# A change to a kernel

A Trainium2 kernel in Tile. Each change is traced through the code before it is run; then its result is given, and at the end why.

## The inputs

From the reference program:

~~~python
D_MODEL = 1024
BATCH = 1
SEQ = 512
DEPTH = 2
S5_WIDTH = D_MODEL // 2
S5_GROUP = 16
S5_GROUPS = S5_WIDTH // S5_GROUP
S5_STATE = 64
DT_MIN = 1e-3
DT_MAX = 1e-1
SB_WIDTH = D_MODEL - S5_WIDTH
SB_HEAD_DIM = 64
SB_HEADS = SB_WIDTH // SB_HEAD_DIM
SB_BLOCK = 128
EVEN_IN = S5_WIDTH + 3 * SB_WIDTH
CONV_WIDTH = D_MODEL
CONV_SIZE = 31
FFN_HIDDEN = 4 * D_MODEL
N_EVEN = (DEPTH + 1) // 2
N_ODD = DEPTH // 2
DEEPNORM_ALPHA = (2 * DEPTH) ** 0.25
DEEPNORM_BETA = (8 * DEPTH) ** -0.25
LN_EPS = 1e-5
kernel_name = "s5_stickbreak_conformer_deepnorm_hybrid"
~~~

The reference program's inputs, by name, type and shape:

~~~text
x: float32 [1, 512, 1024]
ln1_g: float32 [2, 1024]
ln1_b: float32 [2, 1024]
ln2_g: float32 [2, 1024]
ln2_b: float32 [2, 1024]
ffn_w1: float32 [2, 1024, 4096]
ffn_b1: float32 [2, 4096]
ffn_w2: float32 [2, 4096, 1024]
ffn_b2: float32 [2, 1024]
mix_w_in: float32 [1, 1024, 2048]
mix_b_in: float32 [1, 2048]
s5_lambda_re: float32 [1, 32, 64]
s5_lambda_im: float32 [1, 32, 64]
s5_log_dt: float32 [1, 32]
s5_b_re: float32 [1, 32, 64, 16]
s5_b_im: float32 [1, 32, 64, 16]
s5_c_re: float32 [1, 32, 16, 64]
s5_c_im: float32 [1, 32, 16, 64]
s5_d: float32 [1, 512]
s5_w_glu: float32 [1, 512, 1024]
s5_b_glu: float32 [1, 1024]
mix_w_out: float32 [1, 1024, 1024]
mix_b_out: float32 [1, 1024]
conv_w_pw1: float32 [1, 1024, 2048]
conv_b_pw1: float32 [1, 2048]
conv_w_dw: float32 [1, 31, 1024]
conv_b_dw: float32 [1, 1024]
conv_ln_g: float32 [1, 1024]
conv_ln_b: float32 [1, 1024]
conv_w_pw2: float32 [1, 1024, 1024]
conv_b_pw2: float32 [1, 1024]
~~~

## The kernel

This version passes the check below. Parts that the changes do not touch are left out, as marked.

~~~python
import math
from contextlib import ExitStack
import concourse.bass as bass
import concourse.tile as tile
from concourse import mybir
from concourse.masks import make_identity
from concourse._compat import with_exitstack
F32 = mybir.dt.float32
F32R = mybir.dt.float32r
I32 = mybir.dt.int32
AF = mybir.ActivationFunctionType
ALU = mybir.AluOpType
PSUM = bass.MemoryType.PSUM
P = 128
T = 512
H = 256
D = 1024
KT = D // P
ALPHA = 4.0 ** 0.25
EPS = 1e-5
MAGIC = 12582912.0
MASKED = -1e9
LOG2E = 1.4426950408889634
LN2HI = 0.693359375
LN2LO = -2.12194440e-4
INV2PI = 0.15915494309189535
C1 = 6.28125
C2 = 0.0019350051879882812
C3 = 3.0199159819e-07
TWOPI = 6.2831850
# ... lines 31 to 39 stand in the diff
NB = 6
NSLOT = 4
LEAD = 6
TOGETHER = {'fl1': 2}
LN_ON_V = "abcd"
ONE_SUM = "bd"
KEEP_FROM = 8
AHEAD = (5, 4)
FJ = 3
BEFORE = (1, 3, 1, 2)
MIX_BUFS = (3, 4, 1, 3, 3)
WARM = 24
QK_BUFS = (2, 2, 1, 1)
SP_BUFS = {"A": 1, "B": 2, "C": 2}
TABLES_FIRST = (0, 1, 2, 3)
ORDER = "q0 k0 v0 G0 s0 a0sB a0sC a0t q1 k1 y0 a0wB0 a0wC0 a0wC1 a0wB1 a0sA a0vC r G1 s1 a0wA0 v1 a0wA1 a0vB a1sC a1sB y1 q2 a0vA a1wC0 a1wC1 e0 G2 a1sA s2 k2 a1wB0 a0e a1t v2 a1wB1 a1vC y2 a1vB e1 a1wA0 a2sB a1wA1 q3 a1vA a1e e2 G3 a2sC s3 k3 a2wB1 a2t a2wC0 a2wC1 a2vC a2sA a2wB0 R y3 e3 v3 a3sC a2wA0 a2vB a2wA1 a3sB l0 a2vA a2e a3wC0 a3wC1 l1 a3t a3sA a3wB1 l2 l3 a3wA0 a3vC a3wB0 a3wA1 o0 o1 o2 o3 o4 o5 a3vB a3vA a3e o6 o7".split()
class Weights:
    def __init__(self, tc, ahead):
        self.tc, self.nc, self.ahead = tc, tc.nc, ahead
        self.slots, self.units, self.raw, self.urgent, self.fence, self.hold = [], [], None, True, None, False
        self.done, self.got, self.chunk, self.ready, self.kept = 0, 0, {}, {}, {}
        self.turn, self.quads, self.base = None, {}, 0
    def add_slots(self, pool, n):
        self.slots += [(pool, len(self.slots) + i) for i in range(n)]
    def fetch(self, i):
        key, src, nk, ncol, off, width = self.units[i]
        if key not in self.chunk:
            tag, bufs = (f"quad{i % 2}{i // 2 % 2}", 1) if key[0] == "f21" else ("raw", 2)
            pool = self.quad if key[0] == "f21" else self.raw
            self.chunk[key] = pool.tile([P, nk, width], F32, tag=tag, name=f"raw{i}", bufs=bufs)
            self.nc.sync.dma_start(self.chunk[key], src)
# ... lines 71 to 76 left out
    def _prep(self, n):
        nc = self.nc
        while self.done < min(n, len(self.units)):
            key, src, nk, ncol, off, width = self.units[self.done]
# ... lines 81 to 83 left out
            if key[0] == "split":
                w = tuple(pool.tile([P, nk, ncol], F32R, tag=f"w{x}{s}", name=f"w{x}{self.done}", bufs=1) for x in ("hi", "lo"))
                for x, d in zip(w, self.kept[key[1]]):
# ... lines 87 to 90 left out
            if key[0] == "quad":
                raw = self.operand(*key[1:])
            else:
                self.fetch(self.done)
                raw = self.chunk[key][:, :, off : off + ncol]
            hi = pool.tile([P, nk, ncol], F32R, tag=f"whi{s}", name=f"whi{self.done}", bufs=1)
            lo = pool.tile([P, nk, ncol], F32R, tag=f"wlo{s}", name=f"wlo{self.done}", bufs=1)
            if key[0] == "q":
                i0 = nc.scalar.mul(hi, raw, 0.125).ins
                i1 = nc.vector.scalar_tensor_tensor(lo, raw, 0.125, hi.bitcast(F32), op0=ALU.mult, op1=ALU.subtract).ins
            else:
                i0 = nc.scalar.copy(hi, raw).ins
                i1 = nc.vector.tensor_sub(lo, raw, hi.bitcast(F32)).ins
# ... lines 104 to 108 left out
    def load_quads(self, blk, w2, k0, nb):
        src = w2[k0 * P : (k0 + nb) * P].rearrange("(k e p) (f n) -> e f p k n", e=2, p=P, f=2)
        q = self.quads[blk] = {}
        for e, f in ((0, 0), (1, 0), (0, 1), (1, 1)):
            q[e, f] = self.quad.tile([P, nb // 2, T], F32, tag=f"quad{e}{f}", name=f"quad{blk}{e}{f}", bufs=1)
            self.nc.sync.dma_start(q[e, f], src[e, f])
    def operand(self, blk, i):
# ... lines 116 to 119 left out
        elif i == 6:
            sub(b11, b22, b11)
        elif i == 7:
            sub(b12, b22, b12)
        elif i == 4:
            sub(b21, b21, b11)
        return {1: b11, 2: b21, 5: b11, 6: b11, 3: b22, 7: b12, 4: b21}[i]
    def keep(self, i):
        w = self.next()
        self.kept[i] = tuple(self.tc.dram_tile([P, *w[0].shape[1:]], F32, name=f"kept{x}{i}") for x in "hl")
        for x, d in zip(w, self.kept[i]):
# ... lines 131 to 140 left out
def units_of(name, w, k0, nk, cols, width):
    ncol = 1024 // nk
    out = []
    for c in cols:
        base = c // width * width
        src = w[k0 * P : (k0 + nk) * P, base : base + width].rearrange("(k p) n -> p k n", p=P)
        out.append(((name, k0, base), src, nk, ncol, c - base, width))
# ... lines 148 to 152 left out
class Act:
    def __init__(self, tc):
        self.tc, self.nc, self.cur, self.load, self.run = tc, tc.nc, None, None, []
    def __call__(self, out, in_, func, **kw):
# ... lines 157 to 159 left out
        if want != self.cur:
            load = self.nc.scalar.preload_act_table_set(want).ins
            for name in self.run:
                self.tc.add_manual_dep(load, name, NOSYNC, reason="table set")
            self.cur, self.load, self.run = want, load, []
        ins = self.nc.scalar.activation(out, in_, func, **kw).ins
        self.tc.add_manual_dep(ins, self.load.name, NOSYNC, reason="table set")
        self.run.append(ins.name)
@with_exitstack
def kernel_body(ctx: ExitStack, tc: tile.TileContext, a: dict, out: bass.AP):
    nc = tc.nc
    act = Act(tc)
    V, S, G, PE = nc.vector, nc.scalar, nc.gpsimd, nc.tensor
# ... lines 173 to 176 left out
    def page(name, dt=F32R):
        return pgp.tile([P, T], dt, tag="pg", name=name, bufs=24)
    X = [const([P, T], f"X{j}") for j in range(KT)]
    ident = const([P, P], "ident")
    make_identity(nc, ident)
    cf = page("cf", F32)[:, :P]
# ... lines 183 to 186 left out
    V.memset(ones, 1.0 / D)
    V.memset(cf, -1.0)
    V.tensor_copy(negs, cf)
    G.affine_select(cf, cf, pattern=[[-1, P]], compare_op=ALU.is_ge, fill=0.0, base=0, channel_multiplier=1)
    V.tensor_copy(tri, cf)
    S.mul(never, ident, -MASKED)
    cb = const([P, 2], "cb")
    V.memset(cb[:, 0:1], EPS)
    V.memset(cb[:, 1:2], math.pi / 2)
    eps_c, hpi_c = cb[:, 0:1], cb[:, 1:2]
    vecs = ["s5_b_glu", "mix_b_out", "ln1_g", "ln1_b", "ln2_g", "ln2_b", "ffn_b1", "ffn_b2",
            "conv_b_pw1", "conv_b_dw", "conv_ln_g", "conv_ln_b", "conv_b_pw2"]
# ... lines 199 to 205 left out
    def pv(n, i):
        if n == "mix_b_in":
            return PB[:, i : i + 1]
        return PV[:, vrow[n] + i : vrow[n] + i + 1]
    def split(hi, lo, src):
        i0 = S.copy(hi, src).ins
        i1 = V.tensor_sub(lo, src, hi.bitcast(F32)).ins
        return i0.name, i1.name
    def gemm(ps, w, ksl, xs, c0, c1, start=True, stop=True):
        hi, lo = w
        n = len(xs)
        for k in range(n):
            xh, xl = xs[k]
            for i, (u, v) in enumerate(((hi, xh), (hi, xl), (lo, xh))):
                ins = PE.matmul(ps[:, c0:c1], u[:, k, ksl], v[:, c0:c1], start=start and k == 0 and i == 0,
# ... lines 221 to 223 left out
    wpool = wst.enter_context(tc.tile_pool(name="mw", bufs=1))
# ... lines 225 to 227 left out
    s5 = mix.enter_context(tc.tile_pool(name="s5", bufs=1))
    w_in, w_glu, w_out = a["mix_w_in"][0], a["s5_w_glu"][0], a["mix_w_out"][0]
    units = units_of("u", w_in, 0, 8, range(0, 512, 128), 128)
    for o in ORDER:
        if o[0] in "qkv":
            units += units_of(o[0], w_in, 0, 8, [512 * "-qkv".index(o[0]) + 128 * int(o[1])], 128)
        elif o in ("l0", "l2"):
            units += units_of("glu", w_glu, 0, 4, [128 * int(o[1])], 256)
            units += units_of("glu", w_glu, 0, 4, [512 + 128 * int(o[1])], 256)
        elif o in ("o0", "o2", "o4", "o6"):
            units += units_of("mo", w_out, 0, 4, [128 * int(o[1])], 256)
    units += units_of("mo", w_out, 4, 4, range(0, 2 * H, 256), 256)
# ... lines 240 to 260 left out
    W.raw, W.units = s5, units
# ... lines 262 to 291 left out
        ps = (mm if j % 2 else s5ps)(f"xT{j}")
# ... lines 293 to 325 left out
        V.tensor_scalar(o, x, s1, s2, op0=op0, op1=op1)
        return o
    def tt(o, x, y, op):
        V.tensor_tensor(o, x, y, op=op)
        return o
    def stt(o, x, s, y, op0, op1):
        V.scalar_tensor_tensor(o, x, s, y, op0=op0, op1=op1)
        return o
    def exps(x):
# ... lines 335 to 343 left out
        p2 = ki.bitcast(F32)
# ... lines 345 to 357 left out
    act(sn, th, AF.Sin, scale=0.5)
    act(ab, th, AF.Abs)
    act(cs, ab, AF.Sin, bias=hpi_c, scale=-0.5)
# ... lines 361 to 364 left out
    d2, t2 = small(), small()
# ... lines 366 to 432 left out
        V.tensor_tensor(fa, fa, fr, op=ALU.subtract)
        V.tensor_tensor(fa, fa, fb, op=ALU.add)
        ts(fr, fa, MAGIC, MAGIC, ALU.add, ALU.subtract)
        V.tensor_tensor(fa, fa, fr, op=ALU.subtract)
        tc_, ts_ = spage(f"tc{q}", "tabc", 4), spage(f"ts{q}", "tabs", 4)
        act(ts_, fa, AF.Sin, scale=TWOPI)
        act(fb, fa, AF.Abs)
        act(tc_, fb, AF.Sin, bias=hpi_c, scale=-TWOPI)
# ... lines 441 to 451 left out
    def halves(o, op, neg=False):
        def f(x, y):
            for h in range(2):
                hp = slice(h * 64, h * 64 + 64)
# ... lines 456 to 491 left out
    def s5_states(q):
# ... lines 493 to 500 left out
        m1, m2, m3, m4 = (spage(f"m{k}{q}") for k in range(4))
# ... lines 502 to 508 left out
        G.affine_select(dk, q4(r4, q).unsqueeze(2).broadcast_to([P, 4, P]), pattern=[[0, 4], [1, P]],
                        compare_op=ALU.is_gt, fill=0.0, base=0, channel_multiplier=0)
        flat = lambda x: x.rearrange("p r c -> p (r c)")
        V.tensor_tensor_scan(flat(m2), flat(dk), flat(m1), 0.0, op0=ALU.mult, op1=ALU.add)
        V.tensor_tensor_scan(flat(m4), flat(dk), flat(m3), 0.0, op0=ALU.mult, op1=ALU.add)
        n1, n2 = spage(f"n1{q}"), spage(f"n2{q}")
# ... lines 515 to 520 left out
    def s5_outputs(q):
# ... lines 522 to 527 left out
        for r in range(4):
            stt(U[:, 4 * q + r], U[:, 4 * q + r], DD[:, 4 * q + r : 4 * q + r + 1], yp[:, r * P : (r + 1) * P], ALU.mult, ALU.add)
        vv.append(U[:, 4 * q : 4 * q + 4])
    proj_last = []
    Cd = s5.tile([P, 2, 16, 16], F32, tag="Cd", name="Cd")
    def c_states(last):
        with tc.issue_after(last):
            for i in range(2):
                cp = zz(f"cp{i}")
                for b in range(4):
                    PE.transpose(cp[:, b * P : (b + 1) * P], Craw[i][:, b, :], ident)
                cv = cp.rearrange("p (r g q) -> p r g q", g=2, q=16)
                for h in range(2):
                    hp = slice(h * 64, h * 64 + 64)
                    V.tensor_copy(Cd[hp, i], cv[hp, :, h, :])
    def in_proj(tile_i, name):
        w = W.next()
        ps = mm(name)
        proj_last[:] = [gemm(ps, w, slice(0, P), xs, 0, T)]
        return ps, pv("mix_b_in", tile_i)
    Ud = [tc.dram_tile([P, T], F32, name=f"Ud{j}") for j in range(4)]
    for j in range(4):
        ps, b = in_proj(j, f"u{j}") if j else (u0, pv("mix_b_in", 0))
# ... lines 551 to 553 left out
        act(up.rearrange("p (t c) -> p c t", t=4), ps.rearrange("p (c t) -> p c t", t=4), AF.Identity, bias=b)
# ... lines 555 to 558 left out
    def rows_to_columns():
        rows = s5.tile([P, 2, P], F32, tag="sp", name="rows", bufs=6)
        G.memset(rows, 0.0)
        for n in vecs:
            src = a[n].rearrange("a (r f) -> (a r) f", f=P)
            r0, m = vrow[n], a[n].shape[0] * a[n].shape[1] // P
            done = 0
            while done < m:
                half, at = divmod(r0 + done, P)
                c = min(m - done, P - at)
                nc.sync.dma_start(rows[at : at + c, half, :], src[done : done + c])
                done += c
        rows_part.append(rows)
    rows_part = []
    def columns():
        rows, pvp = rows_part[0], mm("pvp")
        for i in range(2):
            PE.transpose(pvp[:, i * P : (i + 1) * P], rows[:, i, :], ident)
        V.tensor_copy(PV, pvp[:, :nrow])
    def projected(n, p):
        s = "qkv".index(n)
        ps, b = in_proj(4 + 4 * s + p, f"{n}{p}")
        t_ = att.tile([P, T], F32, tag=n, name=f"{n}{p}", bufs=QK_BUFS[s])
        act(t_, ps, AF.Identity, bias=b if s else bq8[:, p : p + 1])
        return t_
    cat = [None] * KT
    def attention(p):
        made = {}
        def turned(_):
            vps = mm(f"vt{p}")
            v_ = hq[f"v{p}"]
            for b in range(4):
                PE.transpose(vps[:, b * P : (b + 1) * P], v_[:, b * P : (b + 1) * P], ident)
            vt = made["vt"] = att.tile([P, 4, P], F32, tag="vt", name=f"vt{p}", bufs=QK_BUFS[3])
            S.copy(vt, vps.rearrange("p (b c) -> p b c", b=4))
        groups = {}
        for h in range(2):
            groups[f"A{h}"] = ((h, 0, 0),)
            groups[f"B{h}"] = ((h, 1, 0), (h, 3, 384))
            groups[f"C{h}"] = ((h, 2, 0),)
        at = {(h, kb): (g, o) for g, bl in groups.items() for h, kb, o in bl}
        zs, sps, ws_, summed = {}, {}, {}, [0, 0]
        def scores(c):
# ... lines 602 to 604 left out
            for pair in zip(groups[c + "0"], groups[c + "1"]):
                for h, kb, o in pair:
                    R = slice(64 * h, 64 * h + 64)
                    PE.matmul(zs[f"{c}{h}"][:, o : o + T - P * kb], k_[R, P * kb : P * kb + P], q_[R, P * kb :],
                              start=o == 0, stop=True, skip_group_check=True)
            for pair in zip(groups[c + "0"], groups[c + "1"]):
                for h, _, o in pair:
                    PE.matmul(zs[f"{c}{h}"][:, o : o + P], never, tri, start=False, stop=True, skip_group_check=True)
            for h in range(2):
                softened(f"{c}{h}")
        def softened(g):
            n = H if g[0] == "C" else T
# ... lines 617 to 619 left out
            act(sp, sp, AF.Exp, scale=-1.0)
            act(sp, sp, AF.Ln, bias=1.0)
            stt(sp, z, 0.0, sp, ALU.max, ALU.add)
            hi = att.tile([P, n], F32R, tag=f"sh{g[0]}", name=f"sh{p}{g}", bufs=SP_BUFS[g[0]])
            lo = att.tile([P, n], F32R, tag=f"sl{g[0]}", name=f"sl{p}{g}", bufs=SP_BUFS[g[0]])
            split(hi, lo, sp)
            sps[g] = (hi, lo)
        def weigh(g):
            for h, kb, o in groups[g]:
                for k2 in range(3, kb - 1, -1):
                    g2, o2 = at[h, k2]
                    n = T - P * k2
                    for i in range(2):
                        PE.matmul(zs[g][:, o + P * (k2 - kb) : o + P * (k2 - kb) + n], tri if k2 == kb else negs,
                                  sps[g2][i][:, o2 : o2 + n], start=False, stop=k2 == kb and i == 1, skip_group_check=True)
            n = H if g[0] == "C" else T
# ... lines 636 to 638 left out
        def values(c):
            if "av" not in made:
                made["av"] = psum("av", f"av{p}", MIX_BUFS[2])
            for (_, kb, o), _ in zip(groups[c + "0"], groups[c + "1"]):
                for h in range(2):
                    R = slice(64 * h, 64 * h + 64)
                    summed[h] += 1
                    PE.matmul(made["av"][R, P * kb :], made["vt"][:, kb, R], ws_[f"{c}{h}"][:, o : o + T - P * kb],
                              start=summed[h] == 1, stop=summed[h] == 4, skip_group_check=True)
        def closed(_):
            ch, cl = page(f"ch{p}"), page(f"cl{p}")
            split(ch, cl, made["av"])
# ... lines 651 to 654 left out
    def gelu(q):
        g1 = spage(f"g1{q}")
        act(g1, vv[q], AF.Square)
        ts(g1, g1, GELU_A, 1.0, ALU.mult, ALU.add)
        tt(g1, g1, vv[q], ALU.mult)
        act(g1, g1, AF.Tanh, scale=GELU_C)
        stt(g1, g1, 1.0, vv[q], ALU.add, ALU.mult)
        for t in range(4):
            nc.sync.dma_start(Yd[q].rearrange("(r f) (t c) -> t f r c", r=4, t=4)[t], g1[32 * t : 32 * t + 32])
        yf = att.tile([P, T], F32, tag="wt", name=f"yf{q}", bufs=MIX_BUFS[4])
        nc.sync.dma_start(yf, Yd[q])
        yh, yl = page(f"yh{q}"), page(f"yl{q}")
        act(yh, yf, AF.Copy, scale=0.5)
        stt(yl, yf, 0.5, yh.bitcast(F32), ALU.mult, ALU.subtract)
        ys.append((yh, yl))
    glu_ws = []
    def glu(m):
# ... lines 672 to 674 left out
        sl = slice(m % 2 * P, (m % 2 + 1) * P)
# ... lines 676 to 679 left out
        act(sg, pg_, AF.Sigmoid, bias=pv("s5_b_glu", 4 + m))
        o = spage(f"go{m}").rearrange("p r c -> p (r c)")
        stt(sg, pv_, pv("s5_b_glu", m), sg, ALU.add, ALU.mult)
        V.tensor_copy(o.rearrange("p (c t) -> p t c", t=4), sg.rearrange("p (t c) -> p t c", t=4))
        ch, cl = page(f"gh{m}"), page(f"gl{m}")
        split(ch, cl, o)
        cat[m] = (ch, cl)
    mo_w = []
    def mixed(j):
        if j % 2 == 0:
            mo_w[:] = [W.next()]
        ps = mm(f"acmo0{j}")
        gemm(ps, mo_w[0], slice(j % 2 * P, (j % 2 + 1) * P), cat[0:4], 0, T)
        stt(X[j], X[j], ALPHA, ps, ALU.mult, ALU.add)
    hq, heads = {}, {}
    def mixer_step(o):
# ... lines 696 to 698 left out
        elif k == "a":
# ... lines 700 to 704 left out
    before, traced = None, nc.cur_bb.bb.instructions
    for o in ORDER:
        at = len(traced)
        if o in "rR":
            (columns if o == "R" else rows_to_columns)()
        else:
            mixer_step(o)
        for ins in traced[at:]:
            if ins.engine == PE.engine:
                if before:
                    tc.add_manual_dep(ins, before, NOSYNC, reason="order of the mixer")
                before = ins.name
    def accum(nps, xk, name, ncol, first=True, cols=((0, T),), keep=lambda j: ()):
        nj = ncol // P
        ws = []
        for c0, c1 in cols:
            for j in range(KT):
                if len(ws) <= j // nj:
                    ws.append(W.next())
                ps = nps(f"ac{name}{c0}{j}")
                gemm(ps, ws[j // nj], slice((j % nj) * P, (j % nj + 1) * P), xk, c0, c1)
                x = X[j][:, c0:c1]
                if first:
                    stt(x, x, ALPHA, ps[:, c0:c1], ALU.mult, ALU.add)
                else:
                    tt(x, x, ps[:, c0:c1], ALU.add)
                for k in keep(j):
                    W.keep(k)
    mix.close()
    wp2 = wst.enter_context(tc.tile_pool(name="w2", bufs=1))
    hst = ExitStack()
    hid = hst.enter_context(tc.tile_pool(name="hid", bufs=1, side="right"))
# ... lines 737 to 749 stand in the diff
        return [(page(f"{name}h{j}"), page(f"{name}l{j}")) for j in range(KT)]
    units = units_of("mo", w_out, 4, 4, range(H * 2, D, 256), 512)
    later = []
    for j in range(0, D, 128):
        later += units_of("pw1", a["conv_w_pw1"][0], 0, 8, [j], 256)
        later += units_of("pw1", a["conv_w_pw1"][0], 0, 8, [D + j], 256)
    later += units_of("pw2", a["conv_w_pw2"][0], 0, 8, range(0, D, 128), 256)
    later += units_of("f1l", a["ffn_w1"][1], 0, 8, range(0, LEAD * P, 128), 256)
    kept = [k for j in range(0, 16, 4) for k in (j, j + 2, j + 1, j + 3)] + list(range(16, 24 + LEAD))
    keep_at, n = {}, 0
    for layer in range(2):
        if layer:
            units += [(("split", i), None, 8, 128, 0, 0) for i in range(24 + LEAD)]
            at_turn = len(W.units) + len(units)
        k0 = 0
        for nb in FFN_BLOCKS[layer]:
            if layer:
                units += units_of("f11", a["ffn_w1"][1], 0, 8, range(max(k0, LEAD) * P, (k0 + nb) * P, 128), 128)
                if nb == NB:
                    units += [(("quad", k0, i), None, nb // 2, T, 0, 0) for i in ORDER7]
                else:
                    for c in (0, T):
                        for k, n_ in ((0, 3), (3, 3), (6, 2)):
                            src = a["ffn_w2"][1][(k0 + k) * P : (k0 + k + n_) * P, c : c + T].rearrange("(k p) n -> p k n", p=P)
                            units.append((("f21", k0 + k, c), src, n_, T, 0, T))
                k0 += nb
                continue
            for m in range(k0, k0 + nb, 4):
                units += units_of("f10", a["ffn_w1"][0], 0, 8, range(m * P, min(m + 4, k0 + nb) * P, 128), 256)
# ... lines 779 to 782 left out
            for j in range(0, KT, 4):
                units += units_of("f20", a["ffn_w2"][0], k0, nb, range(j * P, (j + 4) * P, 128), 256)
                if k0 + nb < 32:
# ... lines 786 to 789 left out
            k0 += nb
    W.add_slots(wp2, 5)
    W.raw, W.urgent, W.ahead = wp2, False, 5
    W.units += units
    class LN:
        def __init__(self, name):
            self.n, self.s = name, {}
        def add(self, j, ys, c0, c1):
# ... lines 798 to 800 left out
            else:
                if (c0, 0) not in self.s:
                    self.s[c0, 0] = tmp(f"s{self.n}{c0}")[:, c0:c1]
                tt(self.s[c0, 0], self.s[c0], y, ALU.add)
                self.s[c0] = self.s[c0, 0]
        def colmean(self, srcs, c0, c1, nm, other):
            last = other() if other else None
            ps = stp(f"{nm}p{self.n}{c0}")[:, c0:c1]
            with tc.issue_after(last) if last else ExitStack():
                for i, src in enumerate(srcs):
                    PE.matmul(ps, ones, src, start=i == 0, stop=i == len(srcs) - 1)
            return ps
        def norm(self, ys, c0, c1, others=(None, None)):
            return self.scale(self.centre(ys, c0, c1, others[0]), c0, c1, others[1])
        def centre(self, ys, c0, c1, other=None):
            mu = self.colmean([self.s[c0]], c0, c1, "m", other)
            sq = []
            for j, y in enumerate(ys):
                tt(y[:, c0:c1], y[:, c0:c1], mu, ALU.subtract)
                sq.append(tmp(f"sq{self.n}{c0}{j}")[:, c0:c1])
                act(sq[j], y[:, c0:c1], AF.Square)
            for j in range(0, KT, 2):
# ... lines 823 to 826 left out
        def scale(self, sq, c0, c1, other=None):
            var = self.colmean(sq, c0, c1, "v", other)
            r, t_ = tmp(f"r{self.n}{c0}")[:, c0:c1], tmp(f"t{self.n}{c0}")[:, c0:c1]
            rsqrt(r, t_, var)
            return r
    def rsqrt(r, t_, var):
        act(r, var, AF.Abs_reciprocal_sqrt, bias=eps_c)
        stt(t_, var, EPS, r, ALU.add, ALU.mult)
        tt(t_, t_, r, ALU.mult)
        stt(r, t_, -3.0, r, ALU.add, ALU.mult)
    def ln_to_x(ln, c0, c1, g, b, xs, others):
        r = ln.norm(X, c0, c1, others)
        for j in range(KT):
            y, (xh, xl) = X[j][:, c0:c1], (t_[:, c0:c1] for t_ in xs[j])
            stt(y, y, pv(g[0], g[1] + j), r, ALU.mult, ALU.mult)
            bj = pv(b[0], b[1] + j)
            la = act(xh, y, AF.Identity, bias=bj)
            lv = V.scalar_tensor_tensor(xl, y, bj, xh.bitcast(F32), op0=ALU.add, op1=ALU.subtract).ins
        W.fence = (la.name, lv.name)
    def res_bias(name, b, nxt):
        o = const([P, KT], name)
        stt(o, PV[:, vrow[b[0]] + b[1] : vrow[b[0]] + b[1] + KT], ALPHA,
            PV[:, vrow[nxt[0]] + nxt[1] : vrow[nxt[0]] + nxt[1] + KT], ALU.mult, ALU.add)
        return o
    class Tail:
        def __init__(self, xk, ln, bias):
            self.xk, self.ln, self.bias, self.done = xk, ln, bias, 0
            self.ws = [W.next() for _ in range(len(xk))]
            W.fence = None
        def run(self, n):
            nj = KT // len(self.xk)
            for _ in range(n):
                h, j = divmod(self.done, KT)
                c0, c1 = HALVES[h]
                ps = nps(f"tl{self.ln.n}{c0}{j}")
                last = gemm(ps, self.ws[j // nj], slice((j % nj) * P, (j % nj + 1) * P), self.xk, c0, c1)
                x = X[j][:, c0:c1]
                if self.bias is None:
                    tt(x, ps[:, c0:c1], x, ALU.add)
                else:
                    stt(x, ps[:, c0:c1], self.bias[:, j : j + 1], x, ALU.add, ALU.add)
                self.ln.add(j, X, c0, c1)
                self.done += 1
            return last
    class Lead:
# ... lines 872 to 874 left out
        def run(self, n):
            for _ in range(n):
                W.hold = True
                self.held.append((W.next(), nps(f"{self.name}{len(self.held)}")))
                W.hold = False
                w, ps = self.held[-1]
                last = gemm(ps, w, slice(0, P), self.xs, *HALVES[0])
            return last
        def finish(self):
# ... lines 884 to 887 left out
            for k, (xh, xl) in enumerate(self.xs):
                for (hi, lo), ps in self.held[:n]:
                    for i, (u, v) in enumerate(((hi, xh), (hi, xl), (lo, xh))):
                        PE.matmul(ps[:, c0:c1], u[:, k, :], v[:, c0:c1], start=k == 0 and i == 0, stop=k == KT - 1 and i == 2)
            for w, ps in self.held[n:]:
                gemm(ps, w, slice(0, P), self.xs, c0, c1)
# ... lines 894 to 897 left out
    def tail_norm_lead(xk, name, bias, g, b, lead_n, lead_name, then=None, early=0):
        ln = LN(name)
        t = Tail(xk, ln, bias)
        if then:
            then(t)
        t.run(KT - t.done)
# ... lines 904 to 906 left out
        t.run(2 * KT - t.done)
        ln_to_x(ln, *HALVES[1], g, b, xs, [lambda n=n: lead.run(n) for n in BEFORE[2:]])
        return xs, lead.finish()
    def ffn1(layer, bi, k0, nb, xs, fps, first=()):
        hs = []
        for i in range(nb):
            m = k0 + i
            if i < len(first):
                ps = first[i]
            else:
                ps = fps(f"f{layer}{m}")
                gemm(ps, W.next(), slice(0, P), xs, 0, T)
            r = tmp(f"fr{layer}{m}")
            act(r, ps, AF.Relu, bias=pv("ffn_b1", 32 * layer + m))
            tt(r, r, r, ALU.mult)
            pg_ = page if (i < 4) == (bi % 2 == 0) else hpage
            hh, hl = pg_(f"hh{layer}{m}"), pg_(f"hl{layer}{m}")
            split(hh, hl, r)
            hs.append((hh, hl))
            for k in keep_at.get(("f", m), ()) if layer == 0 else ():
                W.keep(k)
        return hs
    rb = [const([P, KT], "rb0"), res_bias("rb1", ("ln1_b", 0), ("ffn_b2", 0)), res_bias("rb2", ("ln2_b", 0), ("conv_b_pw2", 0)),
          res_bias("rb3", ("ln1_b", 8), ("ffn_b2", 8))]
    for n in ("ln1_g", "ln2_g", "conv_ln_g"):
        c = PV[:, vrow[n] : vrow[n] + a[n].shape[0] * KT]
        ts(c, c, -0.5, None, ALU.mult, ALU.bypass)
    V.tensor_copy(rb[0], PV[:, vrow["mix_b_out"] : vrow["mix_b_out"] + KT])
# ... lines 935 to 940 stand in the diff
            nc.sync.dma_start(wn, a["conv_w_dw"][0][:, f * T : (f + 1) * T])
            ps = stp(f"wd{f}")
# ... lines 943 to 951 stand in the diff
            taps()
        hs = ffn1(0, bi, k0, nb, xs, nps, first if bi == 0 else ())
        if bi < len(FFN_BLOCKS[0]) - 1:
            accum(nps, hs, f"f0{bi}", 1024 // nb, bi == 0, keep=lambda j: keep_at.get(("a", k0, j), ()))
        k0 += nb
# ... lines 957 to 963 stand in the diff
        if j < 2:
            ps[j] = first[2 * j : 2 * j + 2]
        elif (j, c0) not in valued:
            ws[j], ps[j] = ws[j] or (W.next(), W.next()), (nps(f"pv{j}{c0}"), nps(f"pg{j}{c0}"))
        vps, gps = ps[j]
        if j >= 2:
            if (j, c0) not in valued:
                gemm(vps, ws[j][0], slice(0, P), xs, c0, c1)
            valued.add((j, c0))
            if only_value:
                return
            gemm(gps, ws[j][1], slice(0, P), xs, c0, c1)
        sg = tmp(f"csg{j}{c0}")
        act(sg[:, c0:c1], gps[:, c0:c1], AF.Sigmoid, bias=pv("conv_b_pw1", 8 + j))
        hp = hps[j]
# ... lines 979 to 1038 stand in the diff
            if ins.engine in (PE.engine, V.engine, S.engine):
                if ins.engine in queue:
                    tc.add_manual_dep(ins, queue[ins.engine].name, NOSYNC, reason="order of the convolution")
                queue[ins.engine] = ins
    def scaled_x():
        for i in range(KT):
            act(X[i], X[i], AF.Identity, bias=rb[2][:, i : i + 1], scale=ALPHA)
    def add(j, halves):
        for c0, c1 in halves:
            ln.add(j, [x and x[0] for x in acc], c0, c1)
    norms, split_done = {}, {}
    def centred(h):
        norms[h] = ln.centre([x[0] for x in acc], *HALVES[h])
    def scaled_var(h):
        norms[h] = ln.scale(norms[h], *HALVES[h])
        cs_[:] = cs_ or new_x("cs")
    def normalised(h, j0, j1):
        c0, c1 = HALVES[h]
        def out(j):
            split_done[h, j] = split(cs_[j][0][:, c0:c1], cs_[j][1][:, c0:c1], acc[j][0][:, c0:c1])
        for j in range(j0, j1):
            y = acc[j][0][:, c0:c1]
            tt(y, y, norms[h], ALU.mult)
            if j:
                out(j - 1)
            act(y, y, AF.Silu, bias=pv("conv_ln_b", j), scale=pv("conv_ln_g", j))
        if j1 == KT:
            out(KT - 1)
            if h == 0:
                W.fence = split_done[h, FJ]
    def step(o, t=None):
        if o == "t":
            t.run(1)
            return
        k, j, (c0, c1) = o[0], int(o[1]), HALVES[int(o[2])] if len(o) > 2 else (0, T)
        if k == "g":
            W.ahead = AHEAD[j >= n]
            glu_tile(j, c0, c1)
        elif k == "u":
# ... lines 1078 to 1090 stand in the diff
            taps_dve(j, c0, c1)
            add(j, ((c0, c1),) if len(o) > 2 else HALVES)
        elif k == "M":
            centred(j)
        elif k == "Q":
            scaled_var(j)
        elif k == "n":
            part[o] = part.get(o, 0) + 2
            normalised(j, part[o] - 2, part[o])
        else:
            parts = PARTS[len(o) > 2]
            part[o] = part.get(o, 0) + 1
            taps_dve(j, c0, c1, part[o] - 1, parts)
            if part[o] == parts:
                add(j, ((c0, c1),) if len(o) > 2 else HALVES)
    def run(order, t=None):
        for o in order:
            at = len(traced)
            step(o, t)
            in_order(at)
    split_at = CONV_ORDER.index("t")
    run(CONV_ORDER[:split_at])
    def the_rest(t):
        run(CONV_ORDER[split_at:], t)
    W.ahead = AHEAD[0]
    f1 = {}
    def turn():
        wst.close()
        hst.close()
        f1.update((x, ctx.enter_context(tc.tile_pool(name=f"f1{x}", bufs=1, reuse_waits="tile"))) for x in "s1 s2 raw s3 a1 s4 a2 a0 q b w".split())
        W.slots, W.base, W.raw, W.ahead = [], W.done, f1["raw"], NSLOT - 1
# ... lines 1122 to 1126 left out
    xs, first = tail_norm_lead(cs_, "d", None, ("ln1_g", 8), ("ln1_b", 8), LEAD, "fl1", the_rest, 3)
    XT = [None] * KT
    nb_last = FFN_BLOCKS[1][-1]
    def residual():
        for j in range(KT):
            act(X[j], X[j], AF.Identity, bias=rb[3][:, j : j + 1], scale=ALPHA)
        for f in range(2):
            pss = [(stp if f and b < 2 else nps)(f"xt{b}{f}") for b in range(4)]
            for b in range(4):
                for i in range(4):
                    PE.transpose(pss[b][:, i * P : (i + 1) * P], X[4 * f + i][:, b * P : (b + 1) * P], ident)
            for b in range(4):
                XT[2 * b + f] = X[4 * f + b]
                S.copy(X[4 * f + b], pss[b])
    R1 = [page(f"R1{t}", F32) for t in range(2)]
    def rect(m, ps):
        r = page(f"r1{m}", F32)
        act(r, ps, AF.Relu, bias=pv("ffn_b1", 32 + m))
        return r
    def hidden(m):
        ps = stp(f"f1{m}")
        gemm(ps, W.next(), slice(0, P), xs, 0, T)
        return ps
    def split_part(hi, lo, src):
        S.copy(hi, src)
        V.tensor_sub(lo, src, hi.bitcast(F32))
    def pair(m, pss):
        q = f1["q"].tile([P, 8, H], F32, tag="q", name=f"q{m}", bufs=2)
        hi, lo = (f1[f"a{m // 2 % 3}"].tile([P, 7, H], F32R, tag=f"a{x}", name=f"a{x}{m}", bufs=1) for x in "hl")
# ... lines 1156 to 1166 left out
    def seven(blk, As, first):
        bank = {}
        for i in ORDER7:
            wh, wl = W.next()
            chain = {3: 5, 7: 6, 4: 6}.get(i, i)
            for t in range(2):
                if chain == i:
                    bank[i, t] = nps(f"s{blk}{i}{t}")
                ps = bank[chain, t]
                c = slice(t * P, (t + 1) * P)
                for p, (ah, al) in enumerate(As):
                    uh, ul = ah[:, PLACE[i], c], al[:, PLACE[i], c]
                    for n_, (u, v) in enumerate(((uh, wh), (ul, wh), (uh, wl))):
                        PE.matmul(ps, u, v[:, p, :], start=chain == i and p == 0 and n_ == 0, stop=p == len(As) - 1 and n_ == 2,
                                  skip_group_check=True)
            for t in range(2):
                ps = bank[chain, t]
                if i == 1:
                    if first:
                        S.copy(R1[t], ps)
# ... lines 1187 to 1192 left out
    for bi, nb in enumerate(FFN_BLOCKS[1][:-1]):
        if bi:
            W.load_quads(k0, a["ffn_w2"][1], k0, nb)
        As = [pair(m, first[m : m + 2] if bi == 0 else None) for m in range(k0, k0 + nb, 2)]
# ... lines 1197 to 1199 left out
        k0 += nb
    hs = []
    for i in range(nb_last):
# ... lines 1203 to 1206 left out
        hs.append(tuple(x[:, i % 3, :] for x in hl_))
# ... lines 1208 to 1210 left out
    for i, n in enumerate(("ln2_g", "ln2_b")):
        for f in range(2):
            t_ = page(f"gb{i}{f}", F32)
            nc.sync.dma_start(t_, a[n][1:2, f * T : (f + 1) * T].broadcast_to([P, T]))
            gb.append(t_)
    for t_ in gb[:2]:
        act(t_, t_, AF.Copy, scale=-0.5)
    moments = {}
    def part(ps, b, k, w):
        hh, hl = (t_[:, b * P : (b + 1) * P] for t_ in hs[k])
        wh, wl = (t_[:, k % 3, :] for t_ in w)
        for i, (u, v) in enumerate(((hh, wh), (hl, wh), (hh, wl))):
            PE.matmul(ps, u, v, start=k == 0 and i == 0, stop=k == nb_last - 1 and i == 2)
    sts = [f1["b"].tile([P, 2, 6], F32, tag="bst", name=f"bst{b}", bufs=4) for b in range(4)]
    pss = [nps(f"h{b}0") for b in range(4)]
    for k in range(nb_last):
        if k % 3 == 0:
            w = W.next()
        for b in range(4):
            part(pss[b], b, k, w)
    def added(b, f, ps):
        tt(XT[2 * b + f], XT[2 * b + f], ps, ALU.add)
        V.bn_stats(sts[b][:, f, :], XT[2 * b + f])
# ... lines 1234 to 1236 left out
    def block(b):
        mv = f1["b"].tile([P, 4], F32, tag="bmv", name=f"bmv{b}", bufs=2)
        ps = nps(f"h{b}1")
        for k in range(nb_last):
            part(ps, b, k, ws[k // 3])
        added(b, 1, ps)
        V.bn_aggr(mv[:, 0:2], sts[b])
        rsqrt(mv[:, 2:3], mv[:, 3:4], mv[:, 1:2])
        moments[b] = mv
    def finish(b):
        mv = moments[b]
        ys = [XT[2 * b + f] for f in range(2)]
        for f, y in enumerate(ys):
            stt(y, y, mv[:, 0:1], gb[f], ALU.subtract, ALU.mult)
        for f, y in enumerate(ys):
            stt(y, y, mv[:, 2:3], gb[2 + f], ALU.mult, ALU.add)
# ... lines 1253 to 1258 left out
_INS = ["x", "ln1_g", "ln1_b", "ln2_g", "ln2_b", "ffn_w1", "ffn_b1", "ffn_w2", "ffn_b2", "mix_w_in", "mix_b_in",
        "s5_lambda_re", "s5_lambda_im", "s5_log_dt", "s5_b_re", "s5_b_im", "s5_c_re", "s5_c_im", "s5_d", "s5_w_glu",
        "s5_b_glu", "mix_w_out", "mix_b_out", "conv_w_pw1", "conv_b_pw1", "conv_w_dw", "conv_b_dw", "conv_ln_g",
# ... lines 1262 to 1279 left out
~~~

## The check

Each version is built for the chip and then run in the instruction-level simulator with its race detector on. The run must end, and the outputs must be finite and agree with the reference within bounds. A version can fail by a data race, a semaphore race, a deadlock, NaN or inf, wrong values, a read of memory that it has not written, or a refusal by the build. The simulator fills memory that was never written with NaN and refuses most reads of bytes that still belong to an earlier tile. Tile gives a tile its slot at its first write; tiles of one tag take their slots in the order in which the code first writes them, while other ready work may be reordered; a deadlock over slots is found when the kernel is built.

## Change 1, to the kernel above

~~~diff
--- before.py
+++ after.py
@@ -31,9 +31,11 @@
 GELU_C = 0.7978845608028654
 GELU_A = 0.044715
 CONV = 31
-PE_TAPS = ((0, 0, 24, 0, 0, 24, 31, 31), (0, 0, 0, 0, 12, 0, 31, 31))
-PARTS = (5, 4)
-CONV_ORDER = "d2 g0 g1 v0 v0 g2 v1 v0 v0 g3 p2 v1 c2 x0 v1 v1 v0 g4 m2 f2 v1 v3 v3 g5 d5 v3 g6 p5 d7 d6 v3 c5 v3 g70 m5 f5 p6 v40 d4 v40 c6 v40 u71 m6 f6 v40 p70 c70 v41 m70 f70 p41 M0 g71 v41 Q0 c41 p71 m41 n0 n0 n0 n0 v41 t c71 v41 t m71 f71 t M1 Q1 n1 n1 n1 n1".split()
+PE_BLOCKS = (0, 0, 0, 3, 8, 8, 8, 8)
+PARTS = (10, 4)
+CONV_ORDER = ("w3 w4 g0 v0 v0 g1 v0 v0 v0 v0 v0 g2 v0 w5 v0 v0 v1 g3 h3 v1 v1 v1 w6 v1 g4 h4 v1 v1 x0 v1 w7 v1 v1 g5 h5 p30 p40 "
+              "v20 v20 v20 v20 g6 h6 p50 v30 v30 f40 v30 g70 h70 p41 v30 f50 f41 p60 f60 p70 f70 u71 M0 g71 h71 v21 p51 v21 p61 Q0 f51 f61 v21 p71 v21 p31 "
+              "n0 n0 n0 n0 v31 t v31 t f71 v31 t v31 t M1 Q1 n1 n1 n1 n1").split()
 SPLIT_TILES = 1
 FFN_BLOCKS = ((8, 8, 8, 8), (6, 6, 6, 6, 8))
 ORDER7 = (1, 2, 5, 6, 3, 7, 4)
@@ -737,13 +739,13 @@
     nps_ = ctx.enter_context(tc.tile_pool(name="nps", bufs=6, space=PSUM))
     sps_ = ctx.enter_context(tc.tile_pool(name="stp", bufs=2, space=PSUM))
     HALVES = ((0, H), (H, T))
-    PAD = CONV - 1
+    PAD = CONV
     def nps(name):
         return nps_.tile([P, T], F32, tag="n", name=name)
     def stp(name):
         return sps_.tile([P, T], F32, tag="st", name=name)
     def hpage(name, dt=F32R, w=T):
-        return hid.tile([P, PAD + T + 2], dt, tag="hid", name=name, bufs=16)[:, :w]
+        return hid.tile([P, PAD + T + 1], dt, tag="hid", name=name, bufs=16)[:, :w]
     def tmp(name, dt=F32):
         return hid.tile([P, T], dt, tag="tmp", name=name, bufs=8)
     def new_x(name):
@@ -935,6 +937,7 @@
     xs, first = tail_norm_lead(cat[4:8], "a", rb[0], ("ln1_g", 0), ("ln1_b", 0), LEAD, "fl0")
     wdw = hid.tile([P, KT, CONV], F32, tag="wdw", name="wdw")
     mask = hid.tile([P, 32], F32, tag="mask", name="mask")
+    w4 = hid.tile([P, KT, 32], F32, tag="w4", name="w4")
     def taps():
         for f in range(2):
             wn = tmp(f"wn{f}")[:CONV]
@@ -943,9 +946,21 @@
             for i in range(4):
                 PE.transpose(ps[:, i * 32 : i * 32 + CONV], wn[:, i * P : (i + 1) * P], ident[:CONV, :CONV])
             V.tensor_copy(wdw[:, 4 * f : 4 * f + 4, :], ps[:, :P].rearrange("p (i t) -> p i t", t=32)[:, :, :CONV])
-        tt(mask, ident[:, :32], ident[:, 32:64], ALU.add)
-        tt(mask, mask, ident[:, 64:96], ALU.add)
-        tt(mask, mask, ident[:, 96:], ALU.add)
+        ps = stp("w4p")
+        for f in range(2):
+            rows = tmp(f"wr{f}")[:32].rearrange("r (t c) -> r t c", c=32)
+            if f == 0:
+                V.memset(rows[:, 0:1, :], 0.0)
+            nc.sync.dma_start(rows[:, 1 - f :, :], a["conv_w_dw"][0][(0, 15)[f] : (15, 31)[f]].rearrange("t (r c) -> r t c", c=32))
+            byc = tmp(f"wq{f}")[:32]
+            V.tensor_copy(byc.rearrange("r (b c q) -> r b c q", c=32, q=4), rows.rearrange("r (b q) c -> r b c q", q=4))
+            for b in range(4):
+                PE.transpose(ps[:, 128 * f + 32 * b : 128 * f + 32 * b + 32], byc[:, b * P : (b + 1) * P], ident[:32, :32])
+        V.tensor_copy(w4.rearrange("p j (b g) -> p j b g", g=4), ps[:, :H].rearrange("p (b j g) -> p j b g", b=8, g=4))
+        quarter = ident.rearrange("p (c q) -> p q c", q=4)
+        tt(mask, quarter[:, 0], quarter[:, 1], ALU.add)
+        tt(mask, mask, quarter[:, 2], ALU.add)
+        tt(mask, mask, quarter[:, 3], ALU.add)
     k0 = 0
     for bi, nb in enumerate(FFN_BLOCKS[0]):
         if bi == 1:
@@ -957,7 +972,7 @@
     xs, first = tail_norm_lead(hs, "b", rb[1], ("ln2_g", 0), ("ln2_b", 0), 4, "pl")
     acc = [None] * KT
     hps = [None] * KT
-    cps, qs, valued = {}, {}, set()
+    cps, valued = {}, set()
     def glu_tile(j, c0=0, c1=T, only_value=False):
         if c0 == 0 and (j, c0) not in valued:
             hps[j] = hpage(f"hp{j}", F32, PAD + T)
@@ -979,60 +994,54 @@
         if c0 == 0:
             V.memset(hp[:, :PAD], 0.0)
         stt(hp[:, PAD + c0 : PAD + c1], vps[:, c0:c1], pv("conv_b_pw1", j), sg[:, c0:c1], ALU.add, ALU.mult)
-    def part_of(t, g):
-        return slice(32 * g, 32 * g + 32), slice(32 * (t % 4), 32 * (t % 4) + 32)
-    def taps_32(j, c0=0, c1=T):
-        n = PE_TAPS[c0 > 0][j]
-        if not n:
-            return
-        if not Ds[j]:
-            diagonals(j)
-        cps[j, c0] = [nps(f"cw{j}{c0}{g}")[:, c0:c1] for g in range(4)]
-        for t in range(n):
+    def weights_4(j):
+        nb = PE_BLOCKS[j]
+        n, z = 4 * nb, len(Ws)
+        if z % 2 == 0:
+            rooms.append(wp2.tile([P, 8, 256], F32, tag="raw", name=f"W4{j}", bufs=2))
+        Ws[j] = rooms[-1][:, z % 2 * 4 : z % 2 * 4 + 4].rearrange("p a b -> p (a b)")[:, : 32 * n].rearrange("p (t c) -> p t c", c=32)
+        V.tensor_tensor(Ws[j], mask.unsqueeze(1).broadcast_to([P, n, 32]), w4[:, j, :n].unsqueeze(2).broadcast_to([P, n, 32]), op=ALU.mult)
+    def spread(j, c0=0, c1=T):
+        if c0 == 0:
+            Hs[j] = [hpage(f"H{j}{g}", F32, T + 28) for g in range(4)]
+        b0, b1 = c0 and c0 + 28, c1 + 28
+        for g in range(4):
+            src = hps[j][32 * g : 32 * g + 32, b0:b1]
+            src = bass.AP(src.tensor, src.offset, [src.ap[0], [1, 4], [1, b1 - b0]])
+            nc.sync.dma_start(Hs[j][g][:, b0:b1], src)
+    def taps_128(j, c0=0, c1=T):
+        nb = PE_BLOCKS[j]
+        cps[j, c0] = nps(f"cw{j}{c0}")
+        for b in range(nb):
             for g in range(4):
-                R, C = part_of(t, g)
-                PE.matmul(cps[j, c0][g][C, :], Ds[j][t // 16][R, t % 16, :], hps[j][R, t + c0 : t + c1], start=t < 4, stop=t >= n - 4,
-                          tile_position=(R.start, C.start))
-    def diagonals(j):
-        most = max(PE_TAPS[0][j], PE_TAPS[1][j])
-        Ds[j] = [hpage(f"D{j}{i}", F32, T).rearrange("p (t c) -> p t c", c=32) for i in range(-(-most // 16))]
-        for i, D in enumerate(Ds[j]):
-            m = min(16, most - 16 * i)
-            V.tensor_tensor(D[:, :m], mask.unsqueeze(1).broadcast_to([P, m, 32]),
-                            wdw[:, j, 16 * i : 16 * i + m].unsqueeze(2).broadcast_to([P, m, 32]), op=ALU.mult)
-    def copies(j, c0=0, c1=T):
-        qs[j, c0] = [hpage(f"cq{j}{c0}{g}", F32, T)[:, c0:c1] for g in range(4)]
-        for q, ps_ in zip(qs[j, c0], cps[j, c0]):
-            S.copy(q, ps_)
-    def merge(j, c0=0, c1=T):
-        cps[j, c0] = stp(f"cn{j}{c0}")[:, c0:c1]
-        for g in range(4):
-            PE.matmul(cps[j, c0][32 * g : 32 * g + 32, :], mask, qs[j, c0][g], start=True, stop=True, tile_position=(0, 32 * g))
+                PE.matmul(cps[j, c0][32 * g : 32 * g + 32, c0:c1], Ws[j][:, 4 * b + g, :], Hs[j][g][:, 4 * b + c0 : 4 * b + c1],
+                          start=b == 0, stop=b == nb - 1, tile_position=(0, 32 * g))
     def taps_dve(j, c0=0, c1=T, part=0, parts=1):
-        hp, n = hps[j], PE_TAPS[c0 > 0][j]
+        hp, nb = hps[j], PE_BLOCKS[j]
+        n = max(0, 4 * nb - 1)
         if c0 == 0 and part == 0:
             acc[j] = page(f"cy{j}", F32), hpage(f"cz{j}", F32) if n < CONV else None
         y, z = (x and x[:, c0:c1] for x in acc[j])
         if n == CONV:
-            act(y, cps[j, c0], AF.Identity, bias=pv("conv_b_dw", j))
+            act(y, cps[j, c0][:, c0:c1], AF.Identity, bias=pv("conv_b_dw", j))
             return
         if part == 0:
             t = CONV - 1
-            act(y, hp[:, t + c0 : t + c1], AF.Identity, bias=pv("conv_b_dw", j), scale=wdw[:, j, t : t + 1])
+            act(y, hp[:, t + 1 + c0 : t + 1 + c1], AF.Identity, bias=pv("conv_b_dw", j), scale=wdw[:, j, t : t + 1])
             t = CONV - 2
-            last["opened"] = act(z, hp[:, t + c0 : t + c1], AF.Copy, scale=wdw[:, j, t : t + 1])
+            last["opened"] = act(z, hp[:, t + 1 + c0 : t + 1 + c1], AF.Copy, scale=wdw[:, j, t : t + 1])
         todo = list(enumerate(range(CONV - 3, n - 1, -1)))
         for i, t in todo[len(todo) * part // parts : len(todo) * (part + 1) // parts]:
             o = (y, z)[i % 2]
-            stt(o, hp[:, t + c0 : t + c1], wdw[:, j, t : t + 1], o, ALU.mult, ALU.add)
+            stt(o, hp[:, t + 1 + c0 : t + 1 + c1], wdw[:, j, t : t + 1], o, ALU.mult, ALU.add)
         if part == parts - 1:
             tt(y, y, z, ALU.add)
             if n:
-                tt(y, y, cps[j, c0], ALU.add)
+                tt(y, y, cps[j, c0][:, c0:c1], ALU.add)
     ln = LN("c")
     n = KT - SPLIT_TILES
     ws, ps, last = [None] * KT, [None] * KT, {}
-    Ds, part, cs_ = [None] * KT, {}, []
+    Ws, Hs, rooms, part, cs_ = {}, {}, [], {}, []
     queue, traced = {}, nc.cur_bb.bb.instructions
     def in_order(at):
         for ins in traced[at:]:
@@ -1078,13 +1087,11 @@
             W.ahead = AHEAD[j >= n]
             glu_tile(j, c0, c1, True)
         elif k == "p":
-            taps_32(j, c0, c1)
-        elif k == "d":
-            diagonals(j)
-        elif k == "c":
-            copies(j, c0, c1)
-        elif k == "m":
-            merge(j, c0, c1)
+            taps_128(j, c0, c1)
+        elif k == "w":
+            weights_4(j)
+        elif k == "h":
+            spread(j, c0, c1)
         elif k == "x":
             scaled_x()
         elif k == "f":
~~~

### Trace

1. The diff, hunk by hunk.
- Constants: `PE_TAPS` becomes `PE_BLOCKS = (0,0,0,3,8,8,8,8)`, `PARTS` becomes (10, 4), and `CONV_ORDER` is new.
- `PAD` goes from 30 to 31; `hpage` is allocated `PAD + T + 1`.
- `w4` is a new [P, 8, 32] tile of `hid`.
- `taps()`: new tiles of tags `tmp` and `st`, two DMAs, eight transposes; `mask` is regrouped by quarters.
- `qs` is dropped.
- `weights_4`, `spread` and `taps_128` replace `taps_32`, `diagonals`, `copies` and `merge`. They touch tag `raw` of `wp2`, tag `hid` and tag `n`; `taps_dve` shifts its index by 1.
- State becomes `Ws, Hs, rooms`; `step` dispatches `w` and `h`.

2. Page width. Before: 30+512+2 = 544. Now: 31+512+1 = 544. The tag keeps its size; `H` needs 540 and `hp` 543, and both fit. `w4` adds 1 KiB per partition.

3. Does `w4` hold the right numbers? For f=0, `rows[:, 0:1, :]` is zero and `rows[:, 1:, :]` receives taps 0..14; for f=1, 16 rows receive taps 15..30. Thus padded tap u is w[u-1]. `byc` orders each block as (c q), so transposing [32, 128] puts 4c+q on partitions and r = 4j+g on columns. Column 128f+32b+r is block 4f+b, and the `"p (b j g)"` view fits 8·8·4 = 256. So w4[4c+q, j, 4b+g] is padded tap 4b+q of channel 128j+32g+c. All 16 rows are written before `byc` reads them. The transposes share one bank but none accumulates, so the clearing of bits harms nothing.

4. `mask`: `quarter[:, q]` is ident[p, 4c+q], so the sum is 1 where p//4 == c. That agrees with partition 4c+q.

5. `spread` bounds. First half: b0=0, b1=284, and shifts 0..3 read up to column 286; `hp` is written to 31+256-1 = 286. Second half: 284..539 plus 3 gives 542, the last column of 543. A later step of 1 stays in the row, and the Trainium skill lets a DMA source repeat elements. The source shape is [32, 4, n] and the destination [128, n], with equal counts and order (4c+q). Whether the builder takes the two shapes is not shown by the printed lines; it remains open.

6. `taps_128`: the last block b=7 reads 28+c0 : 28+c1, at most 540. The output at 32g with `tile_position=(0, 32 * g)` is one column tile per quadrant. Each quadrant gets `start` once, and the Trainium skill's PSUM page says groups in different quadrants of a bank are independent. `taps_dve` takes taps n..30 with n = 4nb-1 and reads `t + 1`: for nb=3, padded 0..11 on PE are taps 0..10, and 11..30 remain. The arithmetic closes.

7. Slots of tag `raw`. `rooms.append(wp2.tile([P, 8, 256], F32, tag="raw", ..., bufs=2))` runs when `z % 2 == 0`. In `CONV_ORDER` the calls are w3 (z=0, room 0), w4 (z=1), w5 (z=2, room 1), w6 (z=3), w7 (z=4, room 2). Do weight fetches also need this tag meanwhile? The `split` units of layer 1 (30 of them) go from `self.kept` straight into `w{x}{s}` tiles, so the convolution's weights need no raw chunk; that suspicion closes. Three rooms still meet two slots.

8. Can room 2 obtain a slot? Room 0 is read by p30, p40, p41, p31; room 1 by p50, p60, p51, p61. Room 2 is read first by p70. A slot is free only after all accessors of its tile. In the order the PE entries run: p30 p40 p50 p41 p60 p70 g71 p51 p61 p71 p31. So room 0 is held until p31 and room 1 until p61.
`in_order` chains every PE instruction to the one before it: `tc.add_manual_dep(ins, queue[ins.engine].name, NOSYNC, ...)`. Hence p61 and p31 come after p70. p70 reads `Ws[7]`, written by w7's `V.tensor_tensor(Ws[j], ...)`, whose first write needs the slot that p31 or p61 must free. The cycle is w7 → p61 (or p31) → p70 → w7. Moreover V is chained too, so every V operation after w7, from `v1` onward, also stands behind it.

9. Could reordering break the cycle? The PE chain is explicit, and w7 is the only writer of `Ws[7]`. A raw chunk still in a slot would only make it worse. No printed line gives the tag a third slot: `fetch` also says `("raw", 2)`.

10. Tag `hid`, 16 slots, examined separately. Pages 0 and 1 are done after ten `v0` and ten `v1` parts, before g5. After h5: hp2, hp3, H3, H4, H5 make 14. `v20` adds cz2 (15) and hp6 makes 16; H6 must wait for p41 to free H4. p41 needs PE work only up to g70's products and one more tile of tag `n`: cw30, cw40, cw50, pv7, pg7, cw41 are six of six, so it can issue.
After that the holders are hp2, cz2, hp3, H3, H5, H6 = 15 once hp6 has been copied, and cz3 makes 16. hp7, whose first write is in g70, finds none: H5 is read until p51, H6 until p61, H3 until p31, and hp2/cz2 and hp3/cz3 until `v21` and `v31`. p51, p61 and p31 are behind p70 on PE, and p70 needs H7, copied from hp7. The last `v21` is after g71's multiply on V, which also writes hp7. This is a second cycle, independent of the first.

11. Remaining places. `step` dispatches `w` and `h` before the general `else`, and `f` still leads to `taps_dve`. Counts of parts agree: ten `v0`, ten `v1`, four each of `v20`, `v21`, `v30`, `v31`. No leftover reader of `qs` or `Ds` appears in printed code.

12. Weighing. The indices and values close. Two slot cycles are certain on every schedule that obeys the PE chain: the third room of tag `raw` with two slots, and hp7 with sixteen `hid` slots. Slots are settled when the kernel is built, so the cycle should be met there, before any value is computed. Another candidate is a refusal of the DMA's unequal shapes, which no printed line supports. The forecast is a deadlock.

Verdict before the run: it deadlocks (chance of passing: 5 in 100).

### Result

The version deadlocked.

~~~text
DeadlockException: Deadlock detected!
Tile whi144_7243 (needed by I-7245, InstDMACopy from kernel.py::89) is waiting for a slot of tag 'whi0' of pool 'mw' (bufs=1); all of that tag's slots are held by whi136_6375.
Tile wlo144_7244 (needed by I-7246, InstDMACopy from kernel.py::89) is waiting for a slot of tag 'wlo0' of pool 'mw' (bufs=1); all of that tag's slots are held by wlo136_6376.
Tile whi145_7247 (needed by I-7249, InstDMACopy from kernel.py::89) is waiting for a slot of tag 'whi1' of pool 'mw' (bufs=1); all of that tag's slots are held by whi137_6472.
Tile wlo145_7248 (needed by I-7250, InstDMACopy from kernel.py::89) is waiting for a slot of tag 'wlo1' of pool 'mw' (bufs=1); all of that tag's slots are held by wlo137_6473.
Tile whi146_7251 (needed by I-7253, InstDMACopy from kernel.py::89) is waiting for a slot of tag 'whi2' of pool 'mw' (bufs=1); all of that tag's slots are held by whi138_6476.
Tile wlo146_7252 (needed by I-7254, InstDMACopy from kernel.py::89) is waiting for a slot of tag 'wlo2' of pool 'mw' (bufs=1); all of that tag's slots are held by wlo138_6477.
Tile whi147_7255 (needed by I-7257, InstDMACopy from kernel.py::89) is waiting for a slot of tag 'whi3' of pool 'w2' (bufs=1); all of that tag's slots are held by whi139_6624.
Tile wlo147_7256 (needed by I-7258, InstDMACopy from kernel.py::89) is waiting for a slot of tag 'wlo3' of pool 'w2' (bufs=1); all of that tag's slots are held by wlo139_6625.
Tile W47_6458 (needed by I-6459, InstTensorTensor from kernel.py::1003) is waiting for a slot of tag 'raw' of pool 'w2' (bufs=2); all of that tag's slots are held by W43_6155, W45_6271.
Tile whi148_7259 (needed by I-7261, InstDMACopy from kernel.py::89) is waiting for a slot of tag 'whi4' of pool 'w2' (bufs=1); all of that tag's slots are held by whi140_6628.
Tile wlo148_7260 (needed by I-7262, InstDMACopy from kernel.py::89) is waiting for a slot of tag 'wlo4' of pool 'w2' (bufs=1); all of that tag's slots are held by wlo140_6629.
[cut]
~~~

## Trying a fix

Step 8 found it: `W47` of tag `raw` (bufs=2) waits while `W43` and `W45` hold both slots; the weight waits are likely followers. A repair can free the first room before `w7` and, for step 10's `hid` cycle, H3 to H5 before H7. Reordering supplies both.

~~~diff
--- before.py
+++ after.py
@@ -34,6 +34,6 @@
 PE_BLOCKS = (0, 0, 0, 3, 8, 8, 8, 8)
 PARTS = (10, 4)
-CONV_ORDER = ("w3 w4 g0 v0 v0 g1 v0 v0 v0 v0 v0 g2 v0 w5 v0 v0 v1 g3 h3 v1 v1 v1 w6 v1 g4 h4 v1 v1 x0 v1 w7 v1 v1 g5 h5 p30 p40 "
-              "v20 v20 v20 v20 g6 h6 p50 v30 v30 f40 v30 g70 h70 p41 v30 f50 f41 p60 f60 p70 f70 u71 M0 g71 h71 v21 p51 v21 p61 Q0 f51 f61 v21 p71 v21 p31 "
+CONV_ORDER = ("w3 w4 g0 v0 v0 g1 v0 v0 v0 v0 v0 g2 v0 w5 v0 v0 v1 g3 h3 v1 v1 v1 w6 v1 g4 h4 v1 v1 x0 v1 v1 v1 g5 h5 p30 p31 p40 p41 "
+              "v20 v20 v20 v20 f40 w7 g6 h6 p50 p51 v30 v30 f41 v30 g70 h70 v30 f50 f51 p60 f60 p70 f70 u71 M0 g71 h71 v21 p61 v21 Q0 f61 v21 p71 v21 "
               "n0 n0 n0 n0 v31 t v31 t f71 v31 t v31 t M1 Q1 n1 n1 n1 n1").split()
 SPLIT_TILES = 1
~~~

With p31 and p41 before w7, the first room is free for the third. With p31, p41 and p51 early, `hid` peaks at 14 of 16 pages. Early second halves hold more banks of tag `n`: at most five of six, around g6 and g70. Each half still closes before its mean. What remains is what the deadlock hid: the hand-built source of `spread`, a race or wrong values, none of which the trace supports. Chance of passing: 80 in 100.

The patched version passed the check.

The run confirms the order in the simulator; nothing was run on a chip. The patch cures the fault. The forecast's counts are off: `hid` peaks not at "14 of 16" but at 15, with hp5 beside H5; tag `n` reaches six at g70, not "at most five". Building `Ws[7]` during `v1` is given up. Tile 3's 384 weight columns in a `tmp` tile would also avoid a third room, though not step 10's cycle. The `hid` reorder was not tested alone.

## Why change 1 failed

The rule is the stated slot rule with `in_order`: a tile gets its slot at its first write, a slot is free only after all accessors of its tile, and each PE instruction follows the one before it. A third room therefore needs one of the first two rooms to have all its readers before the third's first use. Before the change `diagonals` kept its weights in `hpage` tiles, and the printed convolution wrote no `raw` tile.

On a chip. The build stops while the instructions are being ordered, so no program exists and nothing reaches a chip.

The trace in hindsight. The forecast of a deadlock was right, and step 8 decided it. Step 5's open doubt about a refused DMA shape is settled by the patched version, which keeps the pattern `[1, 4], [1, b1 - b0]` and passed. Step 7's claim that the convolution's weights come through `split` leans partly on left-out lines; the message's DMA waits into `whi` tiles fit it. Step 10's hp7 cycle over 16 `hid` slots recounts correctly, but the printed part of the message does not name it, and no run tested it alone. The patched version lacks it: p31, p41 and p51 all come before h70.

To carry over. When a change packs several weights into shared tiles of one tag, count the tiles opened against `bufs` and find each one's last reader; if a chained engine puts the last readers of all the tiles that hold slots after the first use of the next tile, the build deadlocks.
